# Finer work units for the cross-attention key/value projections and a re-spelled interleaving order for both layers

A Trainium2 kernel in Tile, reviewed for correctness before it was run.

## The reference

~~~python
import math
import jax, jax.numpy as jnp
from jax import lax
import numpy as np
D_MODEL = 1024
BATCH = 1
SEQ = 512
DEPTH = 2
N_MIXERS = 3
MEM_LEN = 256
DA_HEADS = 8
DA_HEAD_DIM = 64
DA_QBLOCK = 128
ROPE_THETA = 10000.0
POOL_WINDOWS = (2, 4, 8, 16)
POOL_GROUPS = len(POOL_WINDOWS)
POOL_GROUP_DIM = D_MODEL // POOL_GROUPS
RET_HEADS = 4
RET_QK_DIM = D_MODEL // RET_HEADS
RET_V_DIM = 2 * RET_QK_DIM
RET_CHUNK = 128
XA_HEADS = 4
XA_HEAD_DIM = D_MODEL // XA_HEADS
D_FF = 2816
DEEPNORM_ALPHA = (2 * DEPTH) ** 0.25
DEEPNORM_BETA = (8 * DEPTH) ** -0.25
LN_EPS = 1e-5
N_DA = len(range(0, DEPTH, N_MIXERS))
N_POOL = len(range(1, DEPTH, N_MIXERS))
N_RET = len(range(2, DEPTH, N_MIXERS))
kernel_name = "hybrid_diffattn_pool_retention_deepnorm"
def layer_norm(x, g, b):
    xf = x.astype(jnp.float32)
    mu = jnp.mean(xf, axis=-1, keepdims=True)
    var = jnp.mean(jnp.square(xf - mu), axis=-1, keepdims=True)
    y = (xf - mu) * lax.rsqrt(var + LN_EPS) * g.astype(jnp.float32) + b.astype(jnp.float32)
    return y.astype(x.dtype)
def rope(x, cos, sin):
    half = x.shape[-1] // 2
    xf = x.astype(jnp.float32)
    x1, x2 = xf[..., :half], xf[..., half:]
    return jnp.concatenate([x1 * cos - x2 * sin, x2 * cos + x1 * sin], axis=-1).astype(x.dtype)
def swiglu_ffn(x, w_in, w_out):
    h = x @ w_in
    g, u = jnp.split(h, 2, axis=-1)
    return (jax.nn.silu(g) * u) @ w_out
def diff_attention(x, w_qkv, w_o, lam_q, lam_k, subln_g, cos, sin, lam_init):
    B, S, _ = x.shape
    H, dk = DA_HEADS, DA_HEAD_DIM
    q, k, v = jnp.split(x @ w_qkv, 3, axis=-1)
    q = q.reshape(B, S, H, 2, dk)
    k = k.reshape(B, S, H, 2, dk)
    v = v.reshape(B, S, H, 2 * dk)
    c5, s5 = cos[:, :, None, None, :], sin[:, :, None, None, :]
    q = rope(q, c5, s5)
    k = rope(k, c5, s5)
    lq = lam_q.astype(jnp.float32)
    lk = lam_k.astype(jnp.float32)
    lam = jnp.exp(jnp.sum(lq[0] * lk[0])) - jnp.exp(jnp.sum(lq[1] * lk[1])) + lam_init
    scale = dk ** -0.5
    nb = S // DA_QBLOCK
    qb = q.reshape(B, nb, DA_QBLOCK, H, 2, dk).transpose(1, 0, 2, 3, 4, 5)
    kpos = jnp.arange(S)
    def block(args):
        qblk, i = args
        s = jnp.einsum('bqhcd,bkhcd->bhcqk', qblk, k).astype(jnp.float32) * scale
        qpos = i * DA_QBLOCK + jnp.arange(DA_QBLOCK)
        mask = kpos[None, :] <= qpos[:, None]
        s = jnp.where(mask, s, jnp.finfo(jnp.float32).min)
        p = jax.nn.softmax(s, axis=-1)
        a = p[:, :, 0] - lam * p[:, :, 1]
        return jnp.einsum('bhqk,bkhe->bqhe', a.astype(v.dtype), v)
    o = lax.map(block, (qb, jnp.arange(nb)))
    o = o.transpose(1, 0, 2, 3, 4).reshape(B, S, H, 2 * dk).astype(jnp.float32)
    o = o * lax.rsqrt(jnp.mean(jnp.square(o), axis=-1, keepdims=True) + LN_EPS)
    o = o * subln_g.astype(jnp.float32) * (1.0 - lam_init)
    return o.reshape(B, S, H * 2 * dk).astype(x.dtype) @ w_o
def pool_mixer(x, w_grp, b_grp, scale):
    B, S, D = x.shape
    xg = x.reshape(B, S, POOL_GROUPS, POOL_GROUP_DIM).astype(jnp.float32)
    cs = jnp.cumsum(xg, axis=1)
    t = jnp.arange(S)
    pooled = []
    for g, w in enumerate(POOL_WINDOWS):
        c = cs[:, :, g]
        prev = jnp.pad(c, ((0, 0), (w, 0), (0, 0)))[:, :S]
        cnt = jnp.minimum(t + 1, w).astype(jnp.float32)[None, :, None]
        pooled.append((c - prev) / cnt)
    pooled = jnp.stack(pooled, axis=2) - xg
    y = jnp.einsum('bsgc,gcd->bsgd', pooled.astype(x.dtype), w_grp) + b_grp
    return y.reshape(B, S, D) * scale
def retention(x, w_qkvg, w_o, cos, sin):
    B, S, _ = x.shape
    H, dk, dv, C = RET_HEADS, RET_QK_DIM, RET_V_DIM, RET_CHUNK
    proj = x @ w_qkvg
    q, k, v, g = jnp.split(proj, [H * dk, 2 * H * dk, 2 * H * dk + H * dv], axis=-1)
    c4, s4 = cos[:, :, None, :], sin[:, :, None, :]
    q = rope(q.reshape(B, S, H, dk), c4, s4).astype(jnp.float32)
    k = rope(k.reshape(B, S, H, dk), c4, s4).astype(jnp.float32) * (dk ** -0.5)
    v = v.reshape(B, S, H, dv).astype(jnp.float32)
    log_gamma = jnp.log(1.0 - jnp.exp2(-5.0 - jnp.arange(H, dtype=jnp.float32)))
    idx = jnp.arange(C, dtype=jnp.float32)
    rel = idx[:, None] - idx[None, :]
    d_intra = jnp.where(rel[None] >= 0,
                        jnp.exp(jnp.maximum(rel, 0.0)[None] * log_gamma[:, None, None]), 0.0)
    q_decay = jnp.exp((idx[:, None] + 1.0) * log_gamma[None, :])
    k_decay = jnp.exp((C - 1.0 - idx[:, None]) * log_gamma[None, :])
    chunk_decay = jnp.exp(C * log_gamma)
    nc = S // C
    def to_chunks(a):
        return a.reshape(B, nc, C, H, a.shape[-1]).transpose(1, 0, 2, 3, 4)
    def step(R, inp):
        qc, kc, vc = inp
        att = jnp.einsum('bihd,bjhd->bhij', qc, kc) * d_intra[None]
        inner = jnp.einsum('bhij,bjhe->bihe', att, vc)
        cross = jnp.einsum('bihd,bhde->bihe', qc, R) * q_decay[None, :, :, None]
        R = R * chunk_decay[None, :, None, None] + jnp.einsum(
            'bjhd,bjhe->bhde', kc * k_decay[None, :, :, None], vc)
        return R, inner + cross
    R0 = jnp.zeros((B, H, dk, dv), jnp.float32)
    _, o = lax.scan(step, R0, (to_chunks(q), to_chunks(k), to_chunks(v)))
    o = o.transpose(1, 0, 2, 3, 4).reshape(B, S, H, dv)
    mu = jnp.mean(o, axis=-1, keepdims=True)
    var = jnp.mean(jnp.square(o - mu), axis=-1, keepdims=True)
    o = ((o - mu) * lax.rsqrt(var + LN_EPS)).reshape(B, S, H * dv).astype(x.dtype)
    return (jax.nn.silu(g) * o) @ w_o
def memory_cross_attention(x, mem, wq, wkv, wo):
    B, S, _ = x.shape
    M = mem.shape[1]
    q = (x @ wq).reshape(B, S, XA_HEADS, XA_HEAD_DIM)
    k, v = jnp.split(mem @ wkv, 2, axis=-1)
    k = k.reshape(B, M, XA_HEADS, XA_HEAD_DIM)
    v = v.reshape(B, M, XA_HEADS, XA_HEAD_DIM)
    s = jnp.einsum('bshd,bmhd->bhsm', q, k).astype(jnp.float32) * (XA_HEAD_DIM ** -0.5)
    p = jax.nn.softmax(s, axis=-1).astype(v.dtype)
    o = jnp.einsum('bhsm,bmhd->bshd', p, v).reshape(B, S, D_MODEL)
    return o @ wo
def setup_inputs(seed: int = 0) -> dict:
    key = jax.random.key(seed)
    ks = jax.random.split(key, 24)
    f32 = jnp.float32
    D, F = D_MODEL, D_FF
    nrm = lambda k, shape, std: jax.random.normal(k, shape, f32) * std
    x = nrm(ks[0], (BATCH, SEQ, D), 1.0)
    mem = nrm(ks[1], (BATCH, MEM_LEN, D), 1.0)
    offset = jax.random.randint(ks[2], (BATCH, 1), 0, 4096, dtype=jnp.int32)
    positions = (jnp.arange(SEQ, dtype=jnp.int32)[None, :] + offset).astype(jnp.int32)
    ffn_w_in = nrm(ks[3], (DEPTH, 2, D, 2 * F), D ** -0.5)
    ffn_w_out = nrm(ks[4], (DEPTH, 2, F, D), F ** -0.5 * DEEPNORM_BETA)
    ln_g = 1.0 + nrm(ks[5], (DEPTH, 4, D), 0.02)
    ln_b = nrm(ks[6], (DEPTH, 4, D), 0.02)
    da_w_qkv = nrm(ks[7], (N_DA, D, 3 * DA_HEADS * 2 * DA_HEAD_DIM), D ** -0.5)
    da_w_o = nrm(ks[8], (N_DA, DA_HEADS * 2 * DA_HEAD_DIM, D),
                 (DA_HEADS * 2 * DA_HEAD_DIM) ** -0.5 * DEEPNORM_BETA)
    da_lam_q = nrm(ks[9], (N_DA, 2, DA_HEAD_DIM), 0.1)
    da_lam_k = nrm(ks[10], (N_DA, 2, DA_HEAD_DIM), 0.1)
    da_subln_g = 1.0 + nrm(ks[11], (N_DA, 2 * DA_HEAD_DIM), 0.02)
    pool_w = nrm(ks[12], (N_POOL, POOL_GROUPS, POOL_GROUP_DIM, POOL_GROUP_DIM),
                 POOL_GROUP_DIM ** -0.5 * DEEPNORM_BETA)
    pool_b = nrm(ks[13], (N_POOL, POOL_GROUPS, POOL_GROUP_DIM), 0.02)
    pool_scale = 1.0 + nrm(ks[14], (N_POOL, D), 0.02)
    ret_w_qkvg = nrm(ks[15], (N_RET, D, 2 * RET_HEADS * RET_QK_DIM + 2 * RET_HEADS * RET_V_DIM),
                     D ** -0.5)
    ret_w_o = nrm(ks[16], (N_RET, RET_HEADS * RET_V_DIM, D),
                  (RET_HEADS * RET_V_DIM) ** -0.5 * DEEPNORM_BETA)
    xa_wq = nrm(ks[17], (DEPTH, D, D), D ** -0.5)
    xa_wkv = nrm(ks[18], (DEPTH, D, 2 * D), D ** -0.5)
    xa_wo = nrm(ks[19], (DEPTH, D, D), D ** -0.5 * DEEPNORM_BETA)
    return {"x": x, "mem": mem, "positions": positions,
            "ffn_w_in": ffn_w_in, "ffn_w_out": ffn_w_out, "ln_g": ln_g, "ln_b": ln_b,
            "da_w_qkv": da_w_qkv, "da_w_o": da_w_o, "da_lam_q": da_lam_q,
            "da_lam_k": da_lam_k, "da_subln_g": da_subln_g,
            "pool_w": pool_w, "pool_b": pool_b, "pool_scale": pool_scale,
            "ret_w_qkvg": ret_w_qkvg, "ret_w_o": ret_w_o,
            "xa_wq": xa_wq, "xa_wkv": xa_wkv, "xa_wo": xa_wo}
def reference(x, mem, positions, ffn_w_in, ffn_w_out, ln_g, ln_b,
              da_w_qkv, da_w_o, da_lam_q, da_lam_k, da_subln_g,
              pool_w, pool_b, pool_scale, ret_w_qkvg, ret_w_o,
              xa_wq, xa_wkv, xa_wo):
    pos = positions.astype(jnp.float32)[..., None]
    da_inv = 1.0 / (ROPE_THETA ** (jnp.arange(0, DA_HEAD_DIM, 2, dtype=jnp.float32) / DA_HEAD_DIM))
    da_ang = pos * da_inv[None, None, :]
    da_cos, da_sin = jnp.cos(da_ang), jnp.sin(da_ang)
    ret_inv = 1.0 / (ROPE_THETA ** jnp.linspace(0.0, 1.0, RET_QK_DIM // 2, dtype=jnp.float32))
    ret_ang = pos * ret_inv[None, None, :]
    ret_cos, ret_sin = jnp.cos(ret_ang), jnp.sin(ret_ang)
    a = DEEPNORM_ALPHA
    for i in range(DEPTH):
        m, j = i % N_MIXERS, i // N_MIXERS
        x = layer_norm(a * x + 0.5 * swiglu_ffn(x, ffn_w_in[i, 0], ffn_w_out[i, 0]),
                       ln_g[i, 0], ln_b[i, 0])
        if m == 0:
            lam_init = 0.8 - 0.6 * math.exp(-0.3 * i)
            h = diff_attention(x, da_w_qkv[j], da_w_o[j], da_lam_q[j], da_lam_k[j],
                               da_subln_g[j], da_cos, da_sin, lam_init)
        elif m == 1:
            h = pool_mixer(x, pool_w[j], pool_b[j], pool_scale[j])
        else:
            h = retention(x, ret_w_qkvg[j], ret_w_o[j], ret_cos, ret_sin)
        x = layer_norm(a * x + h, ln_g[i, 1], ln_b[i, 1])
        x = layer_norm(a * x + memory_cross_attention(x, mem, xa_wq[i], xa_wkv[i], xa_wo[i]),
                       ln_g[i, 2], ln_b[i, 2])
        x = layer_norm(a * x + 0.5 * swiglu_ffn(x, ffn_w_in[i, 1], ffn_w_out[i, 1]),
                       ln_g[i, 3], ln_b[i, 3])
    return x
_drawn_inputs = setup_inputs
def setup_inputs(seed=0):
    import zlib
    import numpy as np
    out = dict(_drawn_inputs(seed))
    spreads = {}
    factors = {'da_lam_q': 8.0, 'da_subln_g': 23.537, 'pool_b': 4.029, 'pool_scale': 25.197}
    for name, (base, spread) in spreads.items():
        noise = np.random.default_rng([zlib.crc32(name.encode()), seed]).standard_normal(out[name].shape)
        drawn = base * np.exp(spread * noise) if base else spread * noise
        out[name] = __import__('jax').numpy.asarray(drawn.astype(out[name].dtype))
    for name, factor in factors.items():
        out[name] = (out[name] * factor).astype(out[name].dtype)
    return out
~~~

## The kernel before

This version passed the check below.

Parts that the change does not touch are left out, as marked.

~~~python
import math
from contextlib import ExitStack, contextmanager, nullcontext
import numpy as np
import concourse.bass as bass
import concourse.tile as tile
from concourse import mybir
F32 = mybir.dt.float32
F32R = mybir.dt.float32r
I32 = mybir.dt.int32
AF = mybir.ActivationFunctionType
ALU = mybir.AluOpType
AX = mybir.AxisListType
PSUM = bass.MemoryType.PSUM
P = 128
D = 1024
S = 512
NT = S // P
KC = D // P
DFF = 2816
FC = DFF // P
DEPTH = 2
MEM = 256
ALPHA = (2 * DEPTH) ** 0.25
EPS = 1e-5
DA_H = 8
DA_DK = 64
XA_H = 4
WINDOWS = (2, 4, 8, 16)
LAM_INIT = 0.8 - 0.6 * math.exp(-0.3 * 0)
NEG = -float(2.0**100)
BAND = P + 16
V_FIRST, LEAD, GAP = 6, 6000, 900
W_SC, W_T, W_O, W_E = (1.1, 1.4, 1.8, 2.2), (0.5, 0.7, 0.9, 1.1), (0.4, 0.8, 0.6, 1.1), (0.6, 0.8)
LT, LO, LS = 2, 3, 4
HALVES = (slice(0, DA_DK), slice(DA_DK, P))
FFN_TURNS = (((0, 1, 2), ()), ((3, 4), (0, 1)), ((5, 6), (2, 3)), ((7, 8), (4, 5)), ((9, 10), (6, 7)))
FFN_LAST = (8, 9, 10)
GATES = {"xa": (1, 2)}
XA_ORDER = ("000s0ss" "qq1q1qq1q1qQ" "r22r2r2rr3rrR333", "qsqs2qsqsqqqQ" "r2r33rrr3rrR3")
LAST = ((0, 0), (0, 1), (1, 0), (1, 1), (0, 2), (1, 2), (0, 3), (1, 3))
TURNS = ((1, 2), (0, 3))
APART, ROUND, LINE = 64, 512, 480
INV_FREQ_BITS = (
    0x3F800000, 0x3F3FF911, 0x3F0FF59A, 0x3ED7E89B, 0x3EA1E89B, 0x3E72D423, 0x3E361887, 0x3E088D77,
    0x3DCCCCCD, 0x3D99940D, 0x3D6655C2, 0x3D2CBA15, 0x3D0186E3, 0x3CC2434F, 0x3C91AD39, 0x3C5A7BF2,
    0x3C23D70A, 0x3BF5B9B0, 0x3BB8449C, 0x3B8A2E77, 0x3B4F3E38, 0x3B1B690D, 0x3AE91528, 0x3AAEC98E,
    0x3A83126F, 0x3A44948C, 0x3A136A16, 0x39DD1725, 0x39A5CB60, 0x3978A815, 0x393A7753, 0x390BD472,
)
def _two_pi_pieces():
    two_pi = 2.0 * math.pi
    pieces, rest = [], two_pi
    for bits in (11, 11, 11):
        e = math.floor(math.log2(abs(rest)))
        unit = 2.0 ** (e - bits + 1)
        c = math.floor(rest / unit) * unit
        pieces.append(c)
        rest -= c
    pieces.append(rest)
    return pieces
def shape_constants():
    p = np.arange(P)
    ident = np.eye(P, dtype=np.float32)
    mask = np.where(p[None, :] > p[:, None], np.float32(NEG), np.float32(0.0)).astype(np.float32)
    quarter, half, e = (p // 32) % 2, (p // 16) % 2, p % 16
    inv = np.array(INV_FREQ_BITS, dtype=np.uint32).view(np.float32)
    rope = np.stack([inv[quarter * 16 + e], np.where(half == 0, -1.0, 1.0)], axis=1).astype(np.float32)
    band = np.zeros((P, 4, 2, BAND), np.float32)
    t = np.arange(BAND)
    for g, w in enumerate(WINDOWS):
        for first in (0, 1):
            cnt = np.minimum(t + 1, w) if first else np.full(BAND, w)
            inside = (t[None, :] >= p[:, None]) & (t[None, :] - p[:, None] < w)
            band[:, g, first, :] = inside * (np.float32(1.0) / cnt.astype(np.float32))[None, :]
            band[:, g, first, :P] -= ident
    return {"ident": ident, "mask": mask, "rope": rope, "band": band}
WAIT = object()
def drain(units):
    for _ in units:
        pass
def few(units, n):
    for _ in range(n):
        next(units, None)
class Trunk:
    def __init__(self, tc, a, out, upto=8):
        self.tc, self.nc, self.a, self.out, self.upto = tc, tc.nc, a, out, upto
        self.side, self.late, self.gates = [], [], []
        self.ln_next_gb, self.kv_bufs, self.raw_rows = None, 8, 4
    def split(self, hi, lo, src):
        return (
            self.nc.scalar.copy(hi, src),
            self.nc.vector.tensor_sub(lo, src, hi.bitcast(F32)),
        )
    def split_scaled(self, hi, lo, src, scale):
        self.nc.scalar.activation(hi, src, AF.Copy, scale=scale)
        self.nc.vector.scalar_tensor_tensor(
            lo, src, scale, hi.bitcast(F32), ALU.mult, ALU.subtract
        )
    def act(self, tag, shape=(P, S), dtype=F32R):
        return self.phase[tag].tile(list(shape), dtype, tag=tag, name=tag, bufs=self.bufs[tag])
    def pair(self, tag, shape=(P, S)):
        return self.act(tag, shape), self.act(tag, shape)
    def pool(self, name, **k):
        return self.tc.tile_pool(name=name, bufs=1, reuse_waits="tile", **k)
    def pad(self, ctx, nbytes):
        if nbytes:
            pool = ctx.enter_context(self.pool("pad"))
            pool.tile([P, nbytes // 4], F32, tag="pad", name="pad")
    def to_x(self, ctx):
        self.pad(ctx, ROUND - APART)
    def to_w(self, ctx):
        self.pad(ctx, APART)
    @contextmanager
    def phase_pool(self, gain, spare, **bufs):
        self.gain, self.spare, self.bufs, self.phase = gain, spare, bufs, {}
        with ExitStack() as ctx:
            for t in bufs:
                if t == "_x":
                    self.to_x(ctx)
                else:
                    self.phase[t] = ctx.enter_context(self.pool(t))
            yield
    @contextmanager
    def stage_pools(self, w, raw, order):
        with ExitStack() as ctx:
            self.stage = {}
            for n in order:
                if n == "wh" == order[0]:
                    self.to_w(ctx)
                if n == "mem":
                    self.to_x(ctx)
                self.stage[n] = ctx.enter_context(self.pool(n))
            self.banks = {n: ctx.enter_context(self.pool(n, space=PSUM)) for n in ("px", "py", "yz")}
            self.w_bufs, self.raw_bufs, self.aux_turn = w, raw, 0
            yield
    def raw_tile(self, shape, tag="raw"):
        return self.stage[tag].tile([P] + list(shape), F32, tag=tag, name=tag, bufs=self.raw_bufs[tag])
    def mm(self, name):
        return self.mmp.tile([P, S], F32, tag="mm", name=name)
    def aux(self, name, tag=None):
        if tag is None:
            tag = list(self.banks)[self.aux_turn % 3]
            self.aux_turn += 1
        return self.banks[tag].tile([P, S], F32, tag=tag, name=name, bufs=2)
    def small(self, tag, shape=(P, 2)):
        return self.smallp.tile(list(shape), F32, tag=tag, name=tag)
    def tmp(self, tag, shape=(P, S)):
        return self.act(tag, shape, F32)
    def mm3(self, out, w, x, start, stop, again=False):
        mm = self.nc.tensor.matmul
        mm(out, w[0], x[0], start=start, stop=False, skip_group_check=again)
        mm(out, w[0], x[1], start=False, stop=False, skip_group_check=again)
        self.last_mm = mm(out, w[1], x[0], start=False, stop=stop, skip_group_check=again)
        return 3 * max(107, out.shape[-1] * 0.42)
    def weave(self, main, side, gap, lead=0):
        self.clock, credit, weight = 0, -lead, 1.0
        for ns in main:
            ns = ns or 0
            self.clock += ns
            credit += ns
            while credit >= gap * weight:
                credit -= gap * weight
                weight = next(side, WAIT)
                if weight is WAIT:
                    credit, weight = 0, 1.0
                weight = weight or 1.0
        self.clock = float("inf")
        drain(side)
    def raw(self, shape, src):
        t = self.raw_tile(shape)
        self.nc.sync.dma_start(t, src)
        return t
    def raw_cols(self, w, c0, width=256):
        raw = self.raw_tile((8, 256))
        self.last_load = self.nc.sync.dma_start(
            raw[:, :, :width], w[:, c0 : c0 + width].rearrange("(k p) n -> p k n", p=P)
        )
        return raw
    def split_weights(self, hi, lo, src):
        if not self.gates:
            return self.split(hi, lo, src)
        gate = self.gates.pop(0)
        act, dve = self.turned if gate == NT and not self.late else self.ends[min(gate, NT - 1)]
        with self.tc.issue_after(act.ins):
            self.nc.scalar.copy(hi, src)
        with self.tc.issue_after(dve.ins):
            self.nc.vector.tensor_sub(lo, src, hi.bitcast(F32))
    def hl(self, shape):
        return (
            self.stage["wh"].tile(shape, F32R, tag="wh", name="wh", bufs=self.w_bufs),
            self.stage["wl"].tile(shape, F32R, tag="wl", name="wl", bufs=self.w_bufs),
        )
    def cols(self, raw, j):
        w = self.hl([P, 8, P])
        self.split_weights(w[0], w[1], raw[:, :, j * P : (j + 1) * P])
        return w
    def raw_quarter(self, w, r0, c0, width):
        raw = self.raw_tile((4 * 256 // width, width))
        rows = w[r0 : r0 + P * 4 * 256 // width, c0 : c0 + width]
        self.last_load = self.nc.sync.dma_start(raw, rows.rearrange("(k p) n -> p k n", p=P))
        return raw
    def raw_keys(self, w, h):
        return [self.raw_quarter(w, 0, h * 256 + j * P, P) for j in range(2)]
    def raw_values(self, w, h):
        return [self.raw_quarter(w, r, D + h * 256, 256) for r in (0, S)]
    def raw_heads(self, w, c0):
        raw = self.raw_tile((2, KC, P))
        for j in range(2):
            c = c0 + j * P
            self.nc.sync.dma_start(raw[:, j], w[:, c : c + P].rearrange("(k p) n -> p k n", p=P))
        return raw
    def cols_rope(self, raw, j, wait=False):
        nc = self.nc
        w = self.hl([P, 8, P])
        src = raw[:, j].rearrange("p k (m h q e) -> p (k m) q h e", m=2, h=2, q=2)
        hi, lo = (t.rearrange("p k (m q h e) -> p (k m) q h e", m=2, q=2, h=2) for t in w)
        nc.scalar.copy(hi, src)
        with self.tc.issue_after(self.turned[1].ins) if wait else nullcontext():
            for q in range(2):
                self.last_low = nc.vector.tensor_sub(
                    lo[:, :, q], src[:, :, q], hi[:, :, q].bitcast(F32)
                )
        return w
    def wide(self, raw):
        got = []
        for half in raw:
            t = self.hl([P, 4, 256])
            self.split_weights(t[0], t[1], half)
            got += [(t[0][:, i], t[1][:, i]) for i in range(4)]
        return got
    def rows(self, w, k0, kn, c0, homes=None):
        got, n = [], self.raw_rows
        for k in range(0, kn, n):
            raw = self.raw_tile((n, S))
            r0 = (k0 + k) * P
# ... lines 235 to 265 left out
    def begin_ln(self, layer, i, scale):
# ... lines 267 to 272 left out
        self.ln_sums = [
            self.smallp.tile([P, 2], F32, tag=f"sums{t}", name="sums", bufs=1) for t in range(NT)
# ... lines 275 to 279 left out
    def ln_add(self, t, half, scale, ps):
        X = self.X[t][:, half * S : (half + 1) * S]
# ... lines 282 to 366 left out
    def new_xt(self):
        self.xh = [self.xtp.tile([P, 4, S], F32R, tag="xh", name="xh") for _ in range(2)]
        self.xl = [self.xtp.tile([P, 4, S], F32R, tag="xl", name="xl") for _ in range(2)]
# ... lines 370 to 381 left out
    def queue_behind(self, ins, first):
        info = mybir.DependencyInfo(mybir.DependencyClass.NoSync, mybir.DependencyReason.DATA)
        self.tc.add_manual_dep(ins.ins, first.ins.name, info, reason="queue_behind")
# ... lines 385 to 395 left out
    def to_tokens(self, parts, w, k0, kn, first, last, scale, homes=(None, None)):
        nc = self.nc
        ws = [None, None]
        for half, t in LAST if last else sorted(LAST):
# ... lines 400 to 408 left out
            else:
                X = self.X[t][:, c]
# ... lines 411 to 639 left out
    def down(self, pairs, w, scale):
# ... lines 641 to 662 left out
        def add(ps, t, half):
            X = self.X[t][:, half * S : (half + 1) * S]
# ... lines 665 to 668 left out
        B = range(2)
# ... lines 670 to 781 left out
    def rope_tables(self):
# ... lines 783 to 788 left out
        V = nc.vector
# ... lines 790 to 793 left out
        M = float(1.5 * 2**23)
# ... lines 795 to 829 left out
    def lam(self):
# ... lines 831 to 836 left out
        d = self.ropep.tile([P, 2], F32, name="lam_d")
        nc.vector.tensor_reduce(d, lq, AX.X, ALU.add)
        nc.scalar.activation(d, d, AF.Exp)
        n = self.ropep.tile([P, 1], F32, name="nlam")
# ... lines 841 to 963 left out
                q = self.mm("q")
                ws = self.cols_rope(rq, h % 2, h == 0)
                yield from self.project(q, ws)
                q = self.da_query(q)
                k = self.mm("k")
                ws = self.cols_rope(rk, h % 2, h == 0)
                if h == 0:
                    with self.tc.issue_after(self.last_low.ins):
                        self.nlam = self.lam()
                yield from self.project(k, ws)
                k = self.da_key(k)
                sm = self.small("sd", (P, NT, 2))
                self.heads.append((self.clock, {"h": h, "q": q, "k": k, "v": vs, "sm": sm}))
            if not vs:
                yield from self.da_values(n, vs)
        yield from self.to_tokens(self.oT[:4], w_o, 0, 4, True, False, ALPHA)
    def da_side(self):
        n = DA_H * NT
        for s in range(n + LS + 2):
            h, i = divmod(s, NT)
            if s < n:
                while h >= len(self.heads) or self.clock < self.heads[h][0] + LEAD:
                    yield WAIT
                self.da_scores(self.heads[h][1], i)
                yield W_SC[i]
            h, i = divmod(s - LT, NT)
            if 0 <= s - LT < n:
                self.da_turn(self.heads[h][1], i)
                yield W_T[i]
            h, i = divmod(s - LO, NT)
            if 0 <= s - LO < n:
                while len(self.heads[h][1]["v"]) < NT:
                    yield WAIT
                self.da_out(self.heads[h][1], i)
                yield W_O[i]
            h, i = divmod(s - LS, NT)
            if 0 <= s - LS < n and i == NT - 1:
                self.da_scale(self.heads[h][1])
                yield W_E[0]
            h, i = divmod(s - LS - 1, NT)
            if 0 <= s - LS - 1 < n and i == NT - 1:
                self.oT[h] = self.da_turn_out(self.heads[h][1])
                yield W_E[1]
    def diff_attention(self, layer, ln):
        self.low_keys = [self.pair("low") for i in range(2)]
        for pair in self.low_keys:
            for m, t in enumerate(pair):
                self.nc.gpsimd.memset(t[HALVES[1 - m]].bitcast(F32), 0.0)
        self.heads, self.oT = [], [None] * DA_H
        self.weave(self.da_main(), self.da_side(), GAP)
        self.begin_ln(layer, ln, 1.0)
        home = lambda tag: lambda: self.pair(tag)
        homes = [[home("qk")] * 4, [home("low"), home("low"), home("p"), home("p")]]
        drain(self.to_tokens(self.oT[4:], self.a["da_w_o"][0], 4, 4, False, True, ALPHA, homes))
    def pool_bands(self):
        nc, L = self.nc, self.layerp
        braw = self.tmp("hb", (P, 4, 2, BAND))
        nc.sync.dma_start(braw, self.a["band"])
        self.bandh, self.bandf = (L.tile([P, 4, BAND], F32R, name=n) for n in ("bandh", "bandf"))
        self.bandl = L.tile([P, 4, 16], F32R, name="bandl")
        nc.scalar.copy(self.bandh, braw[:, :, 0])
        nc.scalar.copy(self.bandf, braw[:, :, 1])
        nc.vector.tensor_sub(
            self.bandl, braw[:, :, 1, :16], self.bandf[:, :, :16].bitcast(F32)
        )
    def pool_loads(self):
        nc = self.nc
        w = self.a["pool_w"][0].rearrange("g k n -> (g k) n")
        self.pool_w = self.tmp("pw", (P, KC, 256))
        nc.sync.dma_start(self.pool_w, w.rearrange("(k p) n -> p k n", p=P))
        rows, self.pool_rows = self.a["pool_b"].rearrange("l g c -> l (g c)"), []
        for half in range(2):
            c = slice(half * S, (half + 1) * S)
            sc, bs = self.tmp("ps"), self.tmp("ps")
            nc.sync.dma_start(sc, self.a["pool_scale"][:, c].to_broadcast([P, S]))
            nc.sync.dma_start(bs, rows[:, c].to_broadcast([P, S]))
            self.pool_rows.append((sc, bs))
    def pool_weights(self):
        nc = self.nc
        for half, (sc, bs) in enumerate(self.pool_rows):
            nc.scalar.mul(bs, bs, 1.0 / ALPHA)
            nc.gpsimd.tensor_tensor(bs, bs, sc, ALU.mult)
            for g in range(2):
                r = self.pool_w[:, 4 * half + 2 * g : 4 * half + 2 * g + 2]
                f = sc[:, None, g * 256 : (g + 1) * 256].to_broadcast([P, 2, 256])
                nc.vector.tensor_tensor(r, r, f, ALU.mult)
        for t in range(NT):
            for half, (sc, bs) in enumerate(self.pool_rows):
                x = self.X[t][:, half * S : (half + 1) * S]
                nc.gpsimd.tensor_tensor(x, x, bs, ALU.add)
    def pool_mixer(self, layer, ln):
        nc = self.nc
        bandh, bandf, bandl = self.bandh, self.bandf, self.bandl
        self.new_xt()
        xs = [[], []]
        for t in range(NT):
            for half in range(2):
                j = 2 * (t % 2) + half
                x = self.xh[t // 2][:, j], self.xl[t // 2][:, j]
                self.x_split = self.split(x[0], x[1], self.X[t][:, half * S : (half + 1) * S])
                xs[half].append(x)
        pooled = []
        mm = nc.tensor.matmul
        yield
        for c in range(KC):
            if c == 2:
                with self.tc.issue_after(split[1].ins):
                    self.pool_weights()
            g = c // 2
            half, o = c // 4, slice((c % 4) * P, (c % 4 + 1) * P)
            pp = self.aux("pp")
            with self.behind():
                for t in range(NT):
                    xh, xl = (x[:, o] for x in xs[half][t])
                    n = BAND if t < NT - 1 else P
                    out = pp[:, t * P : t * P + n]
                    m = (bandf if t == 0 else bandh)[:, g, :n]
                    mm(out, xh, m, start=t == 0, stop=False, skip_group_check=True)
                    if t == 0:
                        m0 = bandl[:, g]
                        mm(out[:, :16], xh, m0, start=False, stop=False, skip_group_check=True)
                    mm(out, xl, m, start=False, stop=t == NT - 1, skip_group_check=True)
            q = self.pair("pooled")
            split = self.split(q[0], q[1], pp)
            pooled.append(q)
            yield
        wg = self.wide([self.pool_w[:, :4], self.pool_w[:, 4:]])
        self.begin_ln(layer, ln, 1.0)
        for t in range(NT):
            o = slice(t * P, (t + 1) * P)
            for half in range(2):
                ps = self.aux("ps")
                for j in range(2):
                    g = half * 2 + j
                    for k in range(2):
                        q = pooled[2 * g + k]
                        self.mm3(
                            ps[:, j * 256 : (j + 1) * 256],
                            (q[0][:, o], q[1][:, o]),
                            wg[2 * g + k],
                            k == 0,
                            k == 1,
                        )
                self.ln_add(t, half, ALPHA, ps)
                yield
            if t < NT - 1:
                self.turn_late()
            self.ln_token(t)
    def load_memory(self, tag=None):
        nc = self.nc
        src = self.a["mem"][0].rearrange("(m p) (h d) -> p m h d", p=P, h=2)
        if tag:
            raw = [[self.tmp(tag) for h in range(2)] for m in range(2)]
            for m in range(2):
                for h in range(2):
                    nc.sync.dma_start(raw[m][h], src[:, m, h])
        else:
            t = self.xtp.tile([P, 2, 2, S], F32, tag="xh", name="memraw")
            nc.sync.dma_start(t, src)
            raw = [[t[:, m, h] for h in range(2)] for m in range(2)]
        self.memT = []
        for c in range(0, KC, 2):
            pt = self.aux("pt") if tag else self.aux("pt", "px") if c % 4 else self.mm("pt")
            pt = pt.rearrange("p (c m n) -> p c m n", c=2, m=2)
            with nullcontext() if tag else self.tc.issue_after(self.amid.ins):
                for i in range(2):
                    for m in range(2):
                        o = (c + i) % 4 * P
                        self.nc.tensor.transpose(
                            pt[:, i, m], raw[m][c // 4][:, o : o + P], self.ident
                        )
            t = tuple(self.stage["mem"].tile([P, 2, MEM], F32R, name=f"mem{c}{n}") for n in "hl")
            self.split(t[0], t[1], pt.rearrange("p c m n -> p c (m n)"))
            self.memT += [(t[0][:, i], t[1][:, i]) for i in range(2)]
        if tag and LINE < 480:
            self.stage["mem"].tile([P, (480 - LINE) // 4], F32, name="mempad")
    def xa_kv(self, w, h, turn=None):
        kt = self.keys.pop(0) if self.keys else None
        if not kt:
            kt = yield from self.xa_k(w, h, turn=turn)
            yield None
        self.kv.append((kt, (yield from self.xa_v(w, h))))
    def xa_k(self, w, h, raw=None, then=None, turn=None):
        rk = raw or self.raw_keys(w, h)
        ps = self.mm("pk").rearrange("p (c n) -> p c n", c=2)
        for j in range(2):
            wk = self.hl([P, KC, P])
            with self.after(self.x_split if raw and not then else ()):
                self.split_weights(wk[0], wk[1], rk[j])
            if then and j == 1:
                then()
            for k in range(KC):
                yield self.mm3(
                    ps[:, j], (wk[0][:, k], wk[1][:, k]), self.memT[k], k == 0, k == KC - 1
                )
            if j == 0:
                yield None
        kt = self.kv_tiles((P, 2, MEM))
        if turn:
            turn()
        self.split(kt[0], kt[1], ps)
        return kt
    def kv_tiles(self, shape):
        return tuple(
            self.kvp.tile(list(shape), F32R, tag="kv", name="kv", bufs=self.kv_bufs) for _ in range(2)
        )
    def xa_v(self, w, h, raw=None):
        wv = self.wide(raw or self.raw_values(w, h))
        ps = self.mm("pv").rearrange("p (m n) -> p m n", m=2)
        for m in range(2):
            o = slice(m * P, (m + 1) * P)
            for k in range(KC):
                mt = self.memT[k]
                yield self.mm3(ps[:, m], (mt[0][:, o], mt[1][:, o]), wv[k], k == 0, k == KC - 1)
            if m == 0:
                yield None
        v = self.kv_tiles((P, 2, MEM))
        self.split(v[0], v[1], ps)
        return v
    def xa_head(self, qs, kt, v):
        nc = self.nc
        pT = [self.pair("pT") for _ in range(2)]
        ps = []
        for tt in range(0, NT, 2):
            sc = self.aux("xs").rearrange("p (t n) -> p t n", t=2)
            for i in range(2):
                o = slice((tt + i) * P, (tt + i + 1) * P)
                for c in range(2):
                    q = qs[c]
                    self.mm3(
                        sc[:, i], (q[0][:, o], q[1][:, o]), (kt[0][:, c], kt[1][:, c]), c == 0, c == 1
                    )
            mx, sm, rc = self.small("mx"), self.small("sm"), self.small("rx")
            nc.vector.tensor_reduce(mx, sc, AX.X, ALU.max, negate=True)
            p = self.tmp("p", (P, 2, MEM))
            for i in range(2):
                nc.scalar.activation(
                    p[:, i], sc[:, i], AF.Exp, bias=mx[:, i : i + 1], accum_out=sm[:, i : i + 1]
                )
            nc.vector.reciprocal(rc, sm)
            for i in range(2):
                nc.vector.tensor_scalar(p[:, i], p[:, i], rc[:, i : i + 1], None, ALU.mult)
            ps.append(p)
            yield
        for tt in range(0, NT, 2):
            p = ps[tt // 2]
            pt = self.aux("pt").rearrange("p (m i n) -> p m i n", m=2, i=2)
            for m in range(2):
                for i in range(2):
                    nc.tensor.transpose(pt[:, m, i], p[:, i, m * P : (m + 1) * P], self.ident)
            for m in range(2):
                o = slice(tt * P, (tt + 2) * P)
                self.split(pT[m][0][:, o], pT[m][1][:, o], pt[:, m].rearrange("p i n -> p (i n)"))
            yield
        for c in range(2):
            e = slice(c * P, (c + 1) * P)
            po = self.aux("xo")
            for m in range(2):
                self.mm3(po, (v[0][:, m, e], v[1][:, m, e]), pT[m], m == 0, m == 1)
            if c == 0:
                o = self.pair("oT" if len(self.oT) < 4 else "xe", (P, 2, S))
            self.split(o[0][:, c], o[1][:, c], po)
            self.oT.append((o[0][:, c], o[1][:, c]))
            yield
    def early_kv(self, layer, ln, heads, raws):
        w, keys = self.a["xa_wkv"][layer], {}
        def load_more():
            keys[1] = self.raw_keys(w, 1)
            with self.tc.issue_after(self.last_load.ins):
                self.pool_loads()
                self.ln_next_gb = self.load_gains(layer, ln)
        for h in range(heads):
            kt = yield from self.xa_k(w, h, keys.get(h, raws[0]), load_more if h == 0 else None)
            self.kv.append((kt, (yield from self.xa_v(w, h, raws[1] if h == 0 else None))))
        self.keys.append((yield from self.xa_k(w, heads)))
    def xa_factors(self):
        nc, F, H = self.nc, self.factors, 2 * P
        a11, a12, a21, s1 = (self.tmp("oT", (P, 4, H)) for i in range(4))
        def part(i, x, o=slice(0, H)):
            self.split(F[i][0][:, :, o], F[i][1][:, :, o], x)
        for t in (2, 3):
            o = slice(t % 2 * P, (t % 2 + 1) * P)
            pts = []
            for half in range(2):
                pt = self.aux("pt", ("py", "yz")[half]).rearrange("p (c n) -> p c n", c=4)
                c0 = half * S
                with self.behind():
                    self.transpose4(pt, [self.X[t][:, c0 + j * P : c0 + (j + 1) * P] for j in range(4)])
                pts.append(pt)
            nc.scalar.copy(a21[:, :, o], pts[0])
            nc.vector.tensor_tensor(s1[:, :, o], pts[1], a21[:, :, o], ALU.subtract)
            part(3, s1[:, :, o], o)
            part(2, pts[1], o)
            yield
        for r, (hi, lo) in zip((a11, a12), F):
            nc.vector.tensor_tensor(r, hi.bitcast(F32), lo.bitcast(F32), ALU.add)
        s2, s4, s3 = s1, a12, a21
        nc.vector.scalar_tensor_tensor(s2, s1, -1.0, a11, ALU.mult, ALU.subtract)
        nc.vector.scalar_tensor_tensor(s4, s2, -1.0, a12, ALU.mult, ALU.subtract)
        part(6, s4)
        yield
        part(4, s2)
        nc.vector.tensor_tensor(s3, a11, a21, ALU.subtract)
        part(5, s3)
        yield
    def xa_queries(self, w, h, q):
        nc, H = self.nc, 2 * P
        def source(row, col):
            c0 = (h + col - 1) * H
            return w[(row - 1) * S : row * S, c0 : c0 + H].rearrange("(k p) n -> p k n", p=P)
        def load(*block):
            t = self.raw_tile((4, H))
            nc.sync.dma_start(t, source(*block))
            return t
        def more(t, *block):
            nc.gpsimd.dma_start(t, source(*block), accum_op=ALU.add)
        def operand(raw):
            v = self.hl([P, 4, H])
            self.split_weights(v[0], v[1], raw)
            return v
        def product(ps, v, a, start=False):
            x = self.factors[a]
            for j in range(2):
                o = slice(j * P, (j + 1) * P)
                for k in range(4):
                    yield self.mm3(
                        ps[:, j], (v[0][:, k, o], v[1][:, k, o]), (x[0][:, k], x[1][:, k]),
                        start and j == k == 0, j == 1 and k == 3, True,
                    )
        bank = lambda t: t.rearrange("p (j n) -> p j n", j=2)
        halves = slice(0, H), slice(H, S)
        scale = (D // XA_H) ** -0.5
        def done(i, half, src, by):
            hi, lo = (t[:, :, halves[half]] for t in q[i])
            self.split_scaled(hi, lo, src, by)
        ra = load(1, 1)
        x = bank(self.aux("x", "px"))
        v = operand(ra)
        more(ra, 1, 2)
        rc = load(2, 1)
        yield from product(x, v, 0, True)
        p1 = self.tmp("p", (P, 2, H))
        nc.scalar.copy(p1, x)
        yield None
        y = bank(self.aux("y", "yz"))
        v = operand(rc)
        rd = load(2, 2)
        yield from product(y, v, 1, True)
        nc.vector.tensor_tensor(p1, y, p1, ALU.add)
        q[0] = self.pair("q", (P, 2, S))
        done(0, 0, p1, scale)
        yield None
        z = bank(self.aux("z", "yz"))
        v = operand(ra)
        more(ra, 2, 2)
        yield from product(z, v, 3, True)
        p5 = self.tmp("p", (P, 2, H))
        nc.scalar.copy(p5, z)
        yield None
        v = operand(rd)
        more(rd, 1, 2)
        yield from product(z, v, 6)
        yield None
        v = operand(ra)
        more(ra, 2, 1)
        yield from product(x, v, 4)
        u2 = self.tmp("p", (P, 2, H))
        q[1] = self.pair("q", (P, 2, S))
        nc.scalar.copy(u2, x)
        nc.vector.tensor_tensor(u2, z, u2, ALU.add)
        done(1, 0, u2, -scale)
        yield None
        yield from product(x, operand(rd), 5)
        nc.vector.tensor_tensor(p5, x, p5, ALU.add)
        done(1, 1, p5, -scale)
        yield None
        yield from product(x, operand(ra), 2)
        done(0, 1, x, scale)
        yield None
    def part(self, units):
        for ns in units:
            if ns is None:
                return
            yield ns
    def xa_main(self, layer):
        wq, wkv = self.a["xa_wq"][layer], self.a["xa_wkv"][layer]
        self.late, second = [], self.xa_factors()
        qs = [[None] * 2 for n in range(2)]
        works = {n: self.xa_queries(wq, 2 * i, qs[i]) for i, n in enumerate("qr")}
        works.update((str(h), self.xa_kv(wkv, h)) for h in range(1, XA_H))
        works["0"] = self.xa_kv(wkv, 0, lambda: next(second))
        for n in XA_ORDER[layer]:
            if n == "s":
                next(second)
            elif n in "QR":
                i = "QR".index(n)
                for j in range(2):
                    q = [(qs[i][j][0][:, c], qs[i][j][1][:, c]) for c in range(2)]
                    self.heads.append((self.clock, 2 * i + j, q))
            else:
                yield from self.part(works[n])
        yield from self.to_tokens(self.oT, self.a["xa_wo"][layer], 0, 4, True, False, ALPHA)
    def xa_side(self):
        for h in range(XA_H):
            while h >= min(len(self.heads), len(self.kv)) or self.clock < self.heads[h][0] + 3000:
                yield WAIT
            yield from self.xa_head(self.heads[h][2], *self.kv[h])
    def cross_attention(self, layer, ln):
        bufs = dict(xe=6, q=4, oT=4)
        self.raw_rows = 2
        if layer == 0:
# ... lines 1375 to 1396 left out
    def run(self):
        tc, nc, a = self.tc, self.nc, self.a
        with ExitStack() as ctx:
            pool = lambda name, bufs, **k: ctx.enter_context(tc.tile_pool(name=name, bufs=bufs, **k))
# ... lines 1401 to 1406 left out
            c = lambda shape, name, dt=F32: self.constp.tile(shape, dt, name=name)
            self.X = [self.tokp.tile([P, D], F32, name=f"X{t}") for t in range(NT)]
# ... lines 1409 to 1471 left out
    def da_constants(self):
        nc, a = self.nc, self.a
        c = lambda shape, name, dt=F32: self.ropep.tile(shape, dt, name=name)
# ... lines 1475 to 1488 left out
_INS = [
# ... lines 1490 to 1493 left out
def kernel(**inputs):
# ... lines 1495 to 1500 left out
    for name, a in given.items():
        a = np.ascontiguousarray(a)
        arrays[f"in_{name}_dram"] = a
        aps[name] = nc.dram_tensor(
            f"in_{name}_dram", a.shape, mybir.dt.from_np(a.dtype), kind="ExternalInput"
        ).ap()
    out = nc.dram_tensor("out_0_dram", (1, S, D), F32, kind="ExternalOutput").ap()
# ... lines 1508 to 1512 left out
~~~

## The change

The change ends a unit of `xa_k` and `xa_v` after each half of the projection, so the evacuation of the PSUM bank into the key or value tiles becomes its own unit. Other matmul work can then be placed between the last product and its `split`, so TensorE does not wait on the copy. `XA_ORDER` is rewritten to match, giving six units per head with keys and values and three for a head whose keys were made early. In layer 1 some units of heads 2 and 3 also move forward between the query products.

~~~diff
--- before.py
+++ after.py
@@ -35,9 +35,9 @@
 HALVES = (slice(0, DA_DK), slice(DA_DK, P))
 FFN_TURNS = (((0, 1, 2), ()), ((3, 4), (0, 1)), ((5, 6), (2, 3)), ((7, 8), (4, 5)), ((9, 10), (6, 7)))
 FFN_LAST = (8, 9, 10)
 GATES = {"xa": (1, 2)}
-XA_ORDER = ("000s0ss" "qq1q1qq1q1qQ" "r22r2r2rr3rrR333", "qsqs2qsqsqqqQ" "r2r33rrr3rrR3")
+XA_ORDER = ("0000s00ss" "qq1q11qq1q11qQ" "r222r2r22rr3rrR33333", "qsqs2qsq2qs3qqQ" "r2r3rr33rrrR33")
 LAST = ((0, 0), (0, 1), (1, 0), (1, 1), (0, 2), (1, 2), (0, 3), (1, 3))
 TURNS = ((1, 2), (0, 3))
 APART, ROUND, LINE = 64, 512, 480
 INV_FREQ_BITS = (
@@ -1155,10 +1155,9 @@
             for k in range(KC):
                 yield self.mm3(
                     ps[:, j], (wk[0][:, k], wk[1][:, k]), self.memT[k], k == 0, k == KC - 1
                 )
-            if j == 0:
-                yield None
+            yield None
         kt = self.kv_tiles((P, 2, MEM))
         if turn:
             turn()
         self.split(kt[0], kt[1], ps)
@@ -1174,10 +1173,9 @@
             o = slice(m * P, (m + 1) * P)
             for k in range(KC):
                 mt = self.memT[k]
                 yield self.mm3(ps[:, m], (mt[0][:, o], mt[1][:, o]), wv[k], k == 0, k == KC - 1)
-            if m == 0:
-                yield None
+            yield None
         v = self.kv_tiles((P, 2, MEM))
         self.split(v[0], v[1], ps)
         return v
     def xa_head(self, qs, kt, v):
~~~

## The check

The check is the build for the chip, then a run in the instruction-level simulator with its race detector on. The run must end, and the outputs must be finite and agree with the reference within bounds. The ways it can end:

A. it passes
B. a data race: two accesses to the same memory (SBUF, PSUM or DRAM) that nothing orders, a PSUM bank conflict among them
C. a semaphore race: a wait that different increments can meet, or an increment or clear that is not ordered with a wait and can change what the wait sees
D. deadlock or hang: instructions wait on each other for ever, whether the build finds the cycle, the simulator stops, or the run times out
E. NaN or inf turns up in an output or on the way
F. wrong values: finite, but they differ from the reference by more than the check allows
G. a read of memory that was never written or still holds another tile's data, or an access out of bounds
H. the build refuses the kernel: no space, an operand or instruction that the hardware rules do not allow, or a check of the builder such as low-precision accumulation
I. the chip stops the program with an error

## The review, before the run

**Unit counts.** `part` runs a generator up to its next `None`.
- `xa_kv` without early keys now has six units: k j=0, k j=1, key split, v m=0, v m=1, value split. With early keys it has three.
- Layer 0's string has six each of `0`, `1`, `2` and `3`, and seven `q` and seven `r`.
- Layer 1's string has three `2`, six `3`, seven `q`, seven `r` and four `s`.
- `xa_queries` has seven `None` units and `xa_factors` has four yields. Every generator reaches its end or its last needed unit, so `self.kv` gets all its heads and `xa_side` cannot spin in the final drain.

**Layer 0 factors.** The string starts `0000s00ss`. The third `0` calls `turn()`, the first step of `second`, and three `s` follow. All four factor steps precede the first `q`. For head 0 the emitted order is the same as before. Safe.

**Layer 1 factors, the least trusted place.** The new string is `qsqs2qsq2qs3qqQ`. Head 0 is not in it, so only `s` advances `second`. What the factor steps write:
- s1 and s2 write the halves of `F[3]` and `F[2]` (`part(3, ...)`, `part(2, ...)`).
- s3 ends with `part(6, s4)`.
- s4 writes `part(4, s2)` and `part(5, s3)`.

What the query units read, in order: q1 factor 0, q2 factor 1, q3 factor 3, q4 factor 6, q5 factor 4 (`yield from product(x, v, 4)`), q6 factor 5, q7 factor 2.

The old order was q1 s1 q2 s2 `2` q3 s3 q4 **s4 q5** q6 q7. The new order is q1 s1 q2 s2 `2` q3 s3 q4 `2` **q5 s4** `3` q6 q7. The fifth query unit therefore emits its matmuls on `self.factors[4]` before `part(4, s2)` has been emitted.

Tile derives dependencies from program order. It cannot make q5 wait for a later write; it would make that write wait for q5's reads. No semaphore repairs this.

**What q5 would read.** The allocation of `self.factors` is not shown. The sizes suggest that factors 4 to 6 are the three pairs of `xe=6` in the phase's pools: six 4 KiB tiles, later taken again by `self.pair("oT" if len(self.oT) < 4 else "xe", ...)`. They would then be fresh tiles in each layer, with no write yet. Their bytes were used by earlier phases, so the read meets another tile's data or memory never written, and the simulator refuses it.

If the factor tiles instead outlived layer 0, the values would be stale and finite. If the bytes were untouched, the simulator would refuse the read too. A builder that insists on a first write before a read would stop earlier still.

**Other places.**
- PSUM: in layer 1 head 2's `pv` stays live while head 3's `pk` starts (`3` before `r2`). That needs two `mm` buffers. The three aux tags take two banks each, which leaves two of the eight banks. Probably safe.
- Key/value tiles: `kv_tiles` are taken and written inside one unit, immediately before `split`. Head 2's values are written before head 3's keys, so ring order holds.
- Early keys: `self.keys.pop(0)` runs at the first `2`, before the first `3`, so head 2 gets the early keys.
- `early_kv`: its extra `None` yields add nothing to the clock or the credit in `weave`, so they do not change its pacing. The hidden caller is a small risk.
- `split_weights` gates: they pop in call order. The first operands in the layer 1 string are still those of `q`, so they are unaffected.
- Accumulation: `product` keeps its start and stop flags, and numerics elsewhere are unchanged.

Chances: A 3%, B 2%, C 1%, D 7%, E 8%, F 10%, G 60%, H 8%, I 1%.

Forecast: G.

## The result

The version read memory that it had not written, or went out of bounds.

~~~text
RuntimeError: Attempt to read data for sbuf tensor xe_16480 (id: 2088) accessed memory that's potentially conflicting with
  - pooled_16097 (line 99, 
~~~

## The repair

A later version passed the same check. Against the failing version:

~~~diff
--- before.py
+++ after.py
@@ -30,19 +30,19 @@
 NEG = -float(2.0**100)
 BAND = P + 16
 V_FIRST, LEAD, GAP = 6, 6000, 900
 W_SC, W_T, W_O, W_E = (1.1, 1.4, 1.8, 2.2), (0.5, 0.7, 0.9, 1.1), (0.4, 0.8, 0.6, 1.1), (0.6, 0.8)
 LT, LO, LS = 2, 3, 4
 HALVES = (slice(0, DA_DK), slice(DA_DK, P))
 FFN_TURNS = (((0, 1, 2), ()), ((3, 4), (0, 1)), ((5, 6), (2, 3)), ((7, 8), (4, 5)), ((9, 10), (6, 7)))
 FFN_LAST = (8, 9, 10)
 GATES = {"xa": (1, 2)}
-XA_ORDER = ("0000s00ss" "qq1q11qq1q11qQ" "r222r2r22rr3rrR33333", "qsqs2qsq2qs3qqQ" "r2r3rr33rrrR33")
+XA_ORDER = ("0000s00ss" "qq1q11qq1q11qQ" "r222r2r22rr3rrR33333", "qsqs2qsq2sq3qqQ" "r2r3rr33rrrR33")
 LAST = ((0, 0), (0, 1), (1, 0), (1, 1), (0, 2), (1, 2), (0, 3), (1, 3))
 TURNS = ((1, 2), (0, 3))
 APART, ROUND, LINE = 64, 512, 480
 INV_FREQ_BITS = (
     0x3F800000, 0x3F3FF911, 0x3F0FF59A, 0x3ED7E89B, 0x3EA1E89B, 0x3E72D423, 0x3E361887, 0x3E088D77,
     0x3DCCCCCD, 0x3D99940D, 0x3D6655C2, 0x3D2CBA15, 0x3D0186E3, 0x3CC2434F, 0x3C91AD39, 0x3C5A7BF2,
     0x3C23D70A, 0x3BF5B9B0, 0x3BB8449C, 0x3B8A2E77, 0x3B4F3E38, 0x3B1B690D, 0x3AE91528, 0x3AAEC98E,
     0x3A83126F, 0x3A44948C, 0x3A136A16, 0x39DD1725, 0x39A5CB60, 0x3978A815, 0x393A7753, 0x390BD472,
 )
~~~

## Why

**The fault.** The layer 1 string of `XA_ORDER` became `"qsqs2qsq2qs3qqQ" "r2r3rr33rrrR33"`. In `xa_main` an `s` runs `next(second)`, one step of `xa_factors`. A `q` runs one unit of the first `xa_queries`.

The steps of `xa_factors` write as follows:
- s1 and s2 write one token tile's share each of factors 3 and 2.
- s3 ends with `part(6, s4)`.
- s4 holds `part(4, s2)` and `part(5, s3)`.

The seven units of `xa_queries` read factors 0, 1, 3, 6, 4, 5 and 2, in that order. The fifth `q` is `yield from product(x, v, 4)`, so it needs s4 behind it.

Counting the letters:
- Before: q1 s1 q2 s2 `2` q3 s3 q4 **s4 q5** q6 q7.
- Failing: q1 s1 q2 s2 `2` q3 s3 q4 `2` **q5 s4** `3` q6 q7.

So q5's matmuls on `self.factors[4]` are issued before any instruction writes that pair. Dependencies follow the order in which the code issues accesses. The later write can be made to wait for this read, but the read has no write to wait for.

**The message.** The refused read is of `xe_16480`, and the message lists its memory as potentially conflicting with `pooled_16097`. `pooled` tiles are made in `pool_mixer`, which the reference's schedule places in layer 1, ahead of that layer's cross-attention. This puts the failing read in layer 1, where the string is wrong. Layer 0 takes all four factor steps before its first `q`.

The tile lay over space that `pooled` had held, and by the order of the code nothing had written factor 4 when q5's matmuls came to read it. The lines that create `self.factors` are left out. The tag `xe`, its `xe=6` buffers and the repair together fit factors 4 to 6 being three `xe` pairs.

**The repair.** One pair of letters is swapped: `q2qs3` becomes `q2sq3`. The order is then q4 `2` **s4 q5** `3` q6 q7. `part(4, s2)` and `part(5, s3)` are issued before q5 and q6 read them, so the read gets a real write to wait for. This cures the fault, since the producer now precedes its consumer.

Everything else in the change stays in the repaired version and passes:
- the unconditional `yield None` in `xa_k` and `xa_v`;
- the new layer 0 string;
- the early `2` and `3` units in layer 1 and its second part.

None of these caused the failure. The finer units only occasioned the re-spelling of the strings.

**Not settled.** The message is cut, so the full list of conflicting tiles and the refused instruction are not shown. `mm3` issues `w[0]` with `x[0]` first, so the high half of factor 4 is the likeliest tile. How a slot was assigned to a tile whose first access is a read is not shown either.

## On a chip

It would do harm: the fifth query unit would multiply by whatever bytes lie in the factor's tile, and because units five to seven add into the same `x` bank, all of head 1's queries and the second token half of head 0's would be wrong, with nothing in the code to raise an error. This rests on the code's order of accesses; no run on a chip is shown.

## The review in hindsight

The review found the fault and chose the right letter. The deciding step was to list what each `s` writes and what each `q` reads, then spell out both strings letter by letter: "The new order is q1 s1 q2 s2 `2` q3 s3 q4 `2` **q5 s4** `3` q6 q7."

It then noted that program order gives q5 no write to wait for. From `xe=6` and the 4 KiB size it inferred that factors 4 to 6 are fresh `xe` tiles over an earlier phase's bytes. The message bears this out, naming an `xe` tile over a `pooled` one.

The places it judged probably safe (the `mm` banks) and in order (the key/value ring) are unchanged in the version that passed. No real flaw shows in the argument.

## What to carry to other kernels

When a schedule is a string of letters that step generators, write out what each step produces and each unit consumes, and check every producer against its consumer in the new spelling. Equal letter counts are not enough: here the failing and repaired strings hold the same letters, and only the order of one `q` and one `s` differs. Automatic dependency tracking orders accesses as the code issues them, so it cannot rescue a read issued before its write.
